# A change to a kernel

A Trainium2 kernel in raw Bass. Each change is traced through the code before it is run; then its result is given, and at the end why.

## The inputs

From the reference program:

~~~python
D_MODEL = 1024
BATCH = 1
SEQ = 512
DEPTH = 1
CHUNK = 64
Q_BLOCK = 128
HEAD_DIM = 64
H_FOX = 8
H_CHK = 8
W_FOX = H_FOX * HEAD_DIM
W_CHK = H_CHK * HEAD_DIM
LEFT_CHUNKS = 8
MAX_REL = 128
N_REL = 2 * MAX_REL + 1
N_BRANCH = 2
D_FF = 4 * D_MODEL
EPS = 1e-6
NEG = -1e30
N_IN = 3 * W_FOX + H_FOX + 3 * W_CHK + N_BRANCH * D_MODEL
SPLITS = tuple(np.cumsum([W_FOX, W_FOX, W_FOX, H_FOX, W_CHK, W_CHK, W_CHK]).tolist())
DEPTH_2 = 2
N_EVEN = (DEPTH_2 + 1) // 2
N_ODD = DEPTH_2 // 2
DN_ALPHA = (2.0 * DEPTH_2) ** 0.25
DN_BETA = (8.0 * DEPTH_2) ** -0.25
LN_EPS = 1e-5
RMS_EPS = 1e-6
GLA_HEADS = 4
GLA_DK = 64
GLA_DV = 128
GLA_GATE_RANK = 16
GLA_TAU = 16.0
GLA_QK = GLA_HEADS * GLA_DK
GLA_V = GLA_HEADS * GLA_DV
GLA_SPLITS = (GLA_QK, GLA_QK, GLA_V, GLA_V, GLA_GATE_RANK)
GLA_IN = sum(GLA_SPLITS)
GLA_OFFSETS = tuple(int(o) for o in np.cumsum(GLA_SPLITS)[:-1])
RW_HEADS = 8
RW_N = 64
RW_W = RW_HEADS * RW_N
RW_DECAY_RANK = 64
RW_A_RANK = 64
RW_GATE_RANK = 160
def setup_inputs(seed=0):
    out = dict(first_inputs(seed))
    for name, value in second_inputs(seed + 1).items():
        if name != "x":
            out[name + "_2"] = value
    return out
def setup_inputs(seed=0):
    import zlib
    import numpy as np
    out = dict(_drawn_inputs(seed))
    spreads = {}
    factors = {'norm1': 7.732,
     'norm2': 3.188,
     'gla_gate_b_2': 7.721,
     'gla_norm_g_2': 8.0,
     'rwkv_w2_2': 2.979,
     'rwkv_a0_2': 8.0,
     'rwkv_k_k_2': 8.0,
     'rwkv_k_a_2': 8.0,
     'rwkv_r_k_2': 3.261,
     'rwkv_ln_g_2': 8.0,
     'rwkv_ln_b_2': 8.0,
     'mla_q_norm_g_2': 8.0,
     'mla_w_q_b_2': 3.131,
     'mla_kv_norm_g_2': 8.0}
    for name, (base, spread) in spreads.items():
        noise = np.random.default_rng([zlib.crc32(name.encode()), seed]).standard_normal(out[name].shape)
        drawn = base * np.exp(spread * noise) if base else spread * noise
        out[name] = __import__('jax').numpy.asarray(drawn.astype(out[name].dtype))
    for name, factor in factors.items():
        out[name] = (out[name] * factor).astype(out[name].dtype)
    return out
~~~

## The kernel

This version passes the check below. Parts that the changes do not touch are left out, as marked.

~~~python
import math
from contextlib import ExitStack
import numpy as np
import concourse.bass as bass
from concourse import mybir
F32 = mybir.dt.float32
F32R = mybir.dt.float32r
BF16 = mybir.dt.bfloat16
I32 = mybir.dt.int32
ACT = mybir.ActivationFunctionType
ALU = mybir.AluOpType
AX = mybir.AxisListType
P = 128
T = 512
D = 1024
KD = D // P
NT = T // P
HD = 64
# ... lines 19 to 28 left out
    def __init__(self, sem):
        self.sem, self.base = sem, 0
    def at(self, n):
        return self.sem, n + self.base
class Chain:
    def __init__(self, eng, signal, before=0):
        self.eng, self.counter, self.before, self.n = eng, signal, before, 0
# ... lines 36 to 40 left out
    def __init__(self, nc, ctx):
        self.nc, self.ctx, self.counters, self.stage_no = nc, ctx, {}, 0
    def sb(self, ctx, name, shape, dtype=F32, side="left"):
        return ctx.enter_context(self.nc.sbuf_tensor(f"{name}_{self.stage_no}", shape, dtype, side=side))
    def alias(self, name, shape, dtype, at):
        return self.nc.alloc_sbuf_tensor_at(f"{name}_{self.stage_no}", shape, dtype, offset=at)
    def ps(self, ctx, name, shape):
        return ctx.enter_context(self.nc.psum_tensor(f"{name}_{self.stage_no}", shape, F32))
    def sig(self, name):
        if name not in self.counters:
            self.counters[name] = Signal(self.ctx.enter_context(self.nc.semaphore(name)))
        return self.counters[name]
    def ended(self, **counts):
        for name, n in counts.items():
            self.counters[name].base += n
        self.stage_no += 1
# ... lines 57 to 61 left out
    nc, ctx = core.nc, core.ctx
    core.x = core.sb(ctx, "x", [P, KD, T])
    core.ident = core.sb(ctx, "ident", [P, P])
    core.ident16 = core.sb(ctx, "ident16", [P, P], BF16)
    core.ones = core.sb(ctx, "ones", [P, P])
    core.mean_ones = core.sb(ctx, "mean_ones", [P, P])
    core.head_ones = core.sb(ctx, "head_ones", [P, P])
    core.centre = core.sb(ctx, "centre", [P, P])
    core.head_ident = core.sb(ctx, "head_ident", [P, HD])
    core.causal_mask = core.sb(ctx, "causal_mask", [P, P], BF16)
    core.chunk_mask = core.sb(ctx, "chunk_mask", [P, P], BF16)
    core.tri = core.sb(ctx, "tri", [P, 3, P])
    core.in_chunk = core.sb(ctx, "in_chunk", [P, CPT, HD])
    core.scan_keep = core.sb(ctx, "scan_keep", [P, T])
    core.pick_pair_head = core.sb(ctx, "pick_pair_head", [P, 4, P])
    core.of_own_chunk = core.sb(ctx, "of_own_chunk", [P, 3, C32])
# ... lines 78 to 88 left out
    places, at = [], 0
# ... lines 90 to 95 left out
    core.places, core.row_tiles = places, -(-at // P)
    core.vec = core.sb(ctx, "vec", [P, core.row_tiles * P])
    core.v = {name: core.vec[:, at:at + n] for name, _, at, n in places}
# ... lines 99 to 139 left out
    core.AH = core.sb(ctx, "act_hi", [P, KD, T], F32R)
    core.AL = core.sb(ctx, "act_lo", [P, KD, T], F32R)
class Span:
    def __init__(self, signal, n):
        self.sem, self.before = signal.sem, signal.base
        signal.base += n
    def at(self, n):
        return self.sem, n + self.before
class Part:
    def __init__(self, g, kt, tiles, pieces, width):
        self.g, self.kt, self.tiles, self.pieces, self.width, self.n = g, kt, tiles, pieces, width, kt * tiles * width
        assert self.n <= KD * P
class Weights:
    LOADS = 3
    def __init__(self, core, ctx):
        self.parts, self.arrivals, self.issued = [], [0] * self.LOADS, 0
        self.raw = [core.sb(ctx, f"w32_{n}", [P, KD * P]) for n in range(self.LOADS)]
        self.landed = [core.sig(f"w_landed{n}") for n in range(self.LOADS)]
        self.hi, self.lo, self.used = core.sig("w_hi_ready"), core.sig("w_lo_ready"), core.sig("w_used")
    def add(self, kt, tiles, pieces, width=P):
# ... lines 160 to 168 left out
        for k0, kt, at, width, src in part.pieces:
# ... lines 170 to 182 left out
    def __init__(self, weights, name, tiles, kt, pieces, group=1):
        self.name, self.tiles, self.kt, self.group = name, tiles, kt, group
        self.parts = [weights.add(kt, min(group, tiles - u), pieces(u)) for u in range(0, tiles, group)]
# ... lines 186 to 192 left out
        last = u % self.group == self.group - 1 or u == self.tiles - 1
        return self.part(u) if k == self.kt - 1 and last else None
    def factors(self, g, s, k):
        (w_hi, w_lo), at = g.split_of(self.part(s.u)), (s.u % self.group * self.kt + k) * P
# ... lines 197 to 199 left out
    def __init__(self, weights, name, kt, pieces, together=1):
        self.name, self.tiles, self.kt, self.group, self.together = name, NT, kt, NT, together
        self.parts = [weights.add(2, 1, pieces(k), T) for k in range(0, kt, 2)]
# ... lines 203 to 213 left out
WHOLE = slice(0, T)
HALVES = (slice(0, T // 2), slice(T // 2, T))
EDGE = 4
class Sub:
    def __init__(self, job, u, cols, group=1):
        self.job, self.u, self.cols, self.group = job, u, cols, group
        self.starts = [job.starts(u, k) if cols.start == 0 else None for k in range(job.kt)]
        self.ends = [job.ends(u, k) if cols.stop == T else None for k in range(job.kt)]
class Gemm:
    BANKS, FEW = 6, 2
    def __init__(self, core, ctx, jobs, norms=(), first_parts=9, slots=5, few_banks=None, bank=None, given=0, few_first=None):
        self.core, self.ctx, self.weights, self.jobs, self.early = core, ctx, core.weights, jobs, first_parts
# ... lines 226 to 229 left out
        self.first, self.end = jobs[0].parts[0].g, jobs[-1].parts[-1].g + 1
        self.subs = []
        tiles = [(j, u) for j in jobs for u in range(j.tiles)]
        starts = {j.name: next(n for n, tile in enumerate(tiles) if tile[0] is j) for j in jobs}
        starts["end"] = len(tiles)
# ... lines 235 to 252 left out
        self.bank = bank or [core.ps(ctx, f"acc{r}", [P, T]) for r in range(self.BANKS)]
        few, before = False, {}
# ... lines 255 to 342 left out
        block = self.ctx.enter_context(self.core.nc.Block())
        @block.sync
        def _(e):
            for hook in hooks:
                hook.sync_first(e)
            w.loads_before(e, self.end + w.LOADS)
        @block.gpsimd
        def _(e):
            for hook in hooks:
                hook.gpsimd_first(e)
            for hook in hooks:
                hook.gpsimd(e)
# ... lines 355 to 414 left out
    def scalar_after(self, e, n):
        return
# ... lines 417 to 432 left out
    def __init__(self, dst, func=None, scale=1.0):
        self.dst, self.func, self.scale = dst, func or ACT.Copy, scale
# ... lines 435 to 451 left out
    def __init__(self, dst, share, shift, first=0):
        self.dst, self.share, self.shift, self.shifted = dst, share, shift, shift.shifted
        self.rest = shift.rest[:, first:first + share.shape[1]]
# ... lines 455 to 465 left out
    def __init__(self, core, ctx, shares, shifted):
        self.shares, self.shifted = shares, shifted
        self.rest = core.sb(ctx, "shift_rest", [P, sum(share.shape[1] for share in shares)])
        self.made = Span(core.sig("shift_made"), 1 + len(shares))
# ... lines 470 to 481 left out
    def __init__(self, core, alpha=1.0, x_ready=always):
        self.x, self.alpha, self.x_ready = core.x, alpha, x_ready
# ... lines 484 to 493 left out
    def __init__(self, r, y, high, low):
        self.r, self.y, self.high, self.low = r, y, high, low
# ... lines 496 to 515 left out
    def __init__(self, gate, y, high, low):
        self.gate, self.y, self.high, self.low = gate, y, high, low
# ... lines 518 to 542 left out
    def __init__(self, gates, y, high, low, gates_ready):
        self.gates, self.y, self.high, self.low, self.gates_ready = gates, y, high, low, gates_ready
# ... lines 545 to 552 left out
        first, second, y = self.gates[:, i, :], self.gates[:, i + KD, :], self.y[:, i % 2, :]
# ... lines 554 to 567 left out
    def __init__(self, core, src, high, low, after=(-1,) * KD):
        self.src, self.high, self.low, self.after = src, high, low, after
        self.hi, self.lo = Span(core.sig("lead_hi"), len(after)), Span(core.sig("lead_lo"), len(after))
    def scalar_after(self, e, n):
        for k, after in enumerate(self.after):
            if after == n:
                e.activation(self.high(k), self.src(k), ACT.Copy).then_inc(self.hi.sem, 1)
    def vector_after(self, e, n):
        for k, after in enumerate(self.after):
# ... lines 577 to 583 left out
    def __init__(self, core, tile, func, after):
        self.tile, self.func, self.after = tile, func, after
        self.done = Span(core.sig("through"), len(after))
    def scalar_after(self, e, n):
        for k, after in enumerate(self.after):
            if after == n:
                e.activation(self.tile(k), self.tile(k), self.func).then_inc(self.done.sem, 1)
# ... lines 591 to 593 left out
    def __init__(self, k, cols, h, after, before):
        self.k, self.cols, self.h, self.after, self.before = k, cols, h, after, before
class Norm(Hook):
    RING, LATE_SQUARES = T * 4, False
    def __init__(self, core, src, n, squares, high=None, low=None, in_place=True, g=None, b=None, eps=0.0, features=D,
                 spans=HALVES, level=(-1, -1), root=(0, 0), scale=(-1, -1), ready=None, readers=(), lane=0, free=None, free_bank=None):
        self.core, self.src, self.n, self.high, self.low, self.in_place = core, src, n, high, low, in_place
        self.g, self.b, self.eps, self.features, self.spans, self.ready = g, b, eps, features, spans, ready
        self.squares, self.level_after, self.root_before = squares, level, root
# ... lines 603 to 635 left out
        bank, at = (self.core.stat_bank[h], T // 2) if self.H == 2 else (self.core.stat_bank[1], 0)
# ... lines 637 to 652 left out
        squares = self.squares_of(q)
# ... lines 654 to 682 left out
        sums, level, at = self.sums_of(h), self.stat_of(h, 0), h * self.quarter
# ... lines 684 to 694 left out
        x, root = self.src(k)[:, self.spans[h]], self.root_of(h)
# ... lines 696 to 749 left out
    def __init__(self, core, mean=(0, 0), centre=(-1, -1), **kinds):
# ... lines 751 to 817 left out
def norm_space(core, ctx, layer_norms=True, at=None, bank=None):
# ... lines 819 to 824 left out
    core.norm_squares = buffer("norm_squares", [P, Norm.RING])
    core.norm_stat = buffer("norm_stat", [P, 2, 3, P])
    if layer_norms:
        core.norm_total = buffer("norm_total", [P, T])
    else:
        core.norm_y = buffer("norm_y", [P, 4, T // 2])
    core.stat_bank = bank or [core.ps(ctx, f"norm_bank{n}", [P, T]) for n in range(2)]
def tile_of(x, at=0):
    return lambda k: x[:, at + k, :]
def operand_of(high, low, at=0):
# ... lines 835 to 1093 left out
    def keep(self, e, t):
        e.wait_ge(*self.turned_x.at(t + 1))
        for half in range(2):
            e.tensor_copy(self.core.x[:, 4 * half:4 * half + 4, t * P:(t + 1) * P],
                          self.raw_banks(t)[half][:, :].rearrange("p (k f) -> p k f", f=P)).then_inc(self.kept_x.sem, 1)
# ... lines 1099 to 1323 left out
class Rope(Hook):
    STEPS = 12
    def __init__(self, core, ctx, A, scratch_at, first):
# ... lines 1327 to 1401 left out
    def table_step(self, e, step):
        ts, stt = e.tensor_scalar, e.scalar_tensor_tensor
        angle, turns, shifted, over = (x[:, :] for x in (self.angle, self.turns, self.shifted, self.over))
# ... lines 1405 to 1431 left out
    def scalar_after(self, e, n):
        if n == self.first + self.STEPS + 1:
            e.wait_ge(*self.made.at(self.STEPS + 1))
            e.activation(self.cosine[:, :], self.shifted[:, :], ACT.Sin).then_inc(self.table.sem, 1)
            e.activation(self.sine[:, :], self.angle[:, :], ACT.Sin, scale=self.sign[:, 0:1]).then_inc(self.table.sem, 1)
class RopeLoad(Hook):
    def __init__(self, rope, free):
        self.rope, self.free = rope, free
# ... lines 1440 to 1442 left out
class RopeFirst(Hook):
    def __init__(self, rope):
        self.rope = rope
    def gpsimd(self, e):
        self.rope.swap(e, 0)
class Results:
    def __init__(self, signal, names):
        self.counter, self.names = signal, list(names)
        self.index = {name: n + 1 for n, name in enumerate(self.names)}
        assert len(self.index) == len(self.names)
        self.marked = 0
    def mark(self, instruction, name):
        assert self.names[self.marked] == name, (self.names[self.marked], name)
        self.marked += 1
        instruction.then_inc(self.counter.sem, 1)
    def at(self, name, it=0, ahead=0):
        return self.counter.at(it * len(self.names) + (ahead * len(self.names) + self.index[name]))
    def before(self, it):
        return self.counter.at(it * len(self.names))
class Named(Span):
    def __init__(self, signal, names):
        super().__init__(signal, len(names))
        self.index, self.marked = {name: n + 1 for n, name in enumerate(names)}, 0
    def mark(self, instruction, name):
        self.marked += 1
        assert self.index[name] == self.marked, (name, self.marked)
        instruction.then_inc(self.sem, 1)
    def of(self, name):
        return self.at(self.index[name])
GLA_HEADS, GLA_RANK, GLA_EXP = 4, 16, 40.0
class Gla(Hook):
    STEP, SPACING = 9.0, 2.5
    def __init__(self, core, ctx, A, first, at, tiles, bank):
# ... lines 1476 to 1492 left out
        pairs, tiles, steps = range(2), range(NT), range(NT + 2)
        each = lambda m, now, names: [f"{s}{m}" for s in names] if 0 <= m < NT else []
# ... lines 1495 to 1515 left out
    def gpsimd(self, e):
        e.wait_ge(*self.free)
        e.dma_start(self.w2[:, :], self.weights).then_inc(self.loaded.sem, 16)
# ... lines 1519 to 1543 left out
    def low_rank_gates(self, e):
        e.wait_ge(*self.loaded.at(16))
# ... lines 1546 to 1550 left out
    def turn_keys(self, e, p):
        e.wait_ge(*self.dve.of(f"kx{p}"))
# ... lines 1553 to 1567 left out
    def updates(self, e, t):
        e.wait_ge(*self.values_there)
        for p in range(2):
            e.wait_ge(*self.pool.of(f"kx{p}{t}"))
            if t:
                e.wait_ge(*self.dve.of(f"S{p}_{4 * t}"))
# ... lines 1574 to 1632 left out
    def decay_sums(self, e, p):
# ... lines 1634 to 1638 left out
        e.wait_ge(*dve.of(f"scan{p}"))
# ... lines 1640 to 1667 left out
    def states(self, e, t):
        for n in range(4 * t + 1, min(4 * t + 5, NCH)):
            for p in range(2):
                e.wait_ge(*self.pe.of(f"U{p}{t}"))
                e.wait_ge(*self.dve.of(f"S{p}_{n - 1}"))
# ... lines 1673 to 1676 left out
    def normalize(self, e, t):
        dve, heads = self.dve, lambda ap: ap.rearrange("p (h f) -> p h f", h=GLA_HEADS)
        total, var, inverse, root = (self.stat[:, t, n, :] for n in range(4))
        e.wait_ge(*self.act.of(f"squareb{t}"))
        dve.mark(e.tensor_reduce(total, heads(self.square[:, :]), AX.X, ALU.add), f"sum{t}")
        e.wait_ge(*dve.of(f"sum{t}"))
# ... lines 1683 to 1686 left out
        if t:
            e.wait_ge(*self.pe.of(f"Y{t - 1}"))
# ... lines 1689 to 1692 left out
        e.wait_ge(*self.act.of(f"root{t}"))
        dve.mark(e.tensor_tensor(heads(self.y[:, :]), heads(self.y[:, :]), spread(root, P, 2), ALU.mult), f"normed{t}")
    def keep(self, e, t):
        e.wait_ge(*self.pe.of(f"Y{t}"))
# ... lines 1697 to 1735 left out
    def roots(self, e, t):
        act = self.act
        e.wait_ge(*self.pe.of(f"O{t}"))
        if t:
            e.wait_ge(*self.dve.of(f"sum{t - 1}"))
        for j in range(2):
            act.mark(e.activation(self.of_half(self.square[:, :], j), self.bank[4 + j][:, 0:2 * P].rearrange("p (h f) -> p h f", h=2),
                                  ACT.Square), f"square{'ab'[j]}{t}")
# ... lines 1744 to 1754 stand in the diff
        for dst, src in ((self.wa[0:HD, :], w2), (self.wa[HD:P, :], a2), (self.g2[:, :], g2[0:P]),
# ... lines 1756 to 1836 stand in the diff
        last_w = core.sb(c, "rw_last_w", [P, PAIRS4, NCH])
# ... lines 1838 to 1848 left out
        block = c.enter_context(nc.Block())
        def bank_of(name):
            return bank[number[name] % BANKS]
        def tiles4(name):
            return bank_of(name)[:, :].rearrange("p (t f) -> p t f", t=NT)
        def own(name, n=0, width=1):
            return bank_of(name)[:, n * P:(n + width) * P].rearrange("p (t w f) -> p t w f", t=NT, f=C32)
        def of_chunks(parts, p, ch):
            return parts[ch // 2][:, p, ch % 2 * NT * HD:(ch % 2 + 1) * NT * HD]
        def taker(name):
            s, p = name.split(".")
            if s[:2] == "MT":
# ... lines 1861 to 1870 stand in the diff
            def decays(p):
                e.wait_ge(*dve.of(f"scan.{p}"))
                pool.mark(e.tensor_tensor(cx[:, :], cw[:, :], decay[:, p, :], ALU.subtract), f"cx.{p}")
            def keys(p):
                e.wait_ge(*dve.of(f"kx.{p}"))
                e.wait_ge(*act.of(f"En.{p}"))
                if p >= 2:
                    e.wait_ge(*pe.of(f"TV.{p - 2}"))
                pool.mark(e.tensor_tensor(kh[p % 2][:, :], k2, En[:, :], ALU.mult), f"kh.{p}")
            def decayed(p):
                e.wait_ge(*dve.of(f"Q.{p}"))
# ... lines 1882 to 1884 left out
                for ch in range(CPT):
                    first = 0 if ch else 1
                    g = of_chunks(G, p, ch).rearrange("p (t k) -> p t k", k=HD)[:, first:, :]
                    e.wait_ge(*dve.of(f"G{ch}.{p}"))
                    last = e.tensor_tensor(g, g, spread(last_w[:, p, CPT * first + ch - 1:NCH - 1:CPT], HD, 2), ALU.mult)
                pool.mark(last, f"G_decayed.{p}")
            def gates(p):
                out = o[:, o_at + p, :]
# ... lines 1893 to 1909 stand in the diff
            def free(name):
# ... lines 1911 to 1913 left out
            def fill(name, emit, *needs):
                free(name)
                for need in needs:
                    e.wait_ge(*need)
                pe.mark(emit(bank_of(name)), name)
# ... lines 1919 to 1927 left out
            def over_chunks(lhsT, rhs, width):
                def emit(b):
# ... lines 1930 to 1948 left out
            def turn(src):
                def emit(b):
                    for t in range(NT):
                        last = e.transpose(b[:, t * P:(t + 1) * P], src[:, t * P:(t + 1) * P], core.ident[:, :])
                    return last
                return emit
            def norm_sums(p):
                if p:
                    e.wait_ge(*dve.of(f"BONUS.{p - 1}"))
                e.wait_ge(*act.of(f"sq.{p}"))
# ... lines 1959 to 1962 left out
            def norm_roots(p):
                e.wait_ge(*act.of(f"root.{p}"))
# ... lines 1965 to 1967 left out
                pe.mark(last, f"ROOT.{p}")
# ... lines 1969 to 1974 stand in the diff
                    free(f"MT{j}.{p}")
                a, b = ar[p % 2][:, 0, :], bh[p % 2]
# ... lines 1977 to 1986 left out
            def level(p, power):
                for j in J:
# ... lines 1989 to 1993 left out
                    both = TX[power.bit_length() % 2 ^ 1]
# ... lines 1995 to 2014 left out
            def begin(p):
                fill(f"TA.{p}", turn(ar[p % 2][:, 0, :]))
                fill(f"TB.{p}", turn(bh[p % 2]))
                e.wait_ge(*dve.of(f"rh.{p}"))
                score_both("BA", p, bh[p % 2])
                e.wait_ge(*pool.of(f"kh.{p}"))
                score_both("KAa", p, kh[p % 2])
            def keys(p):
                score_both("KAb", p, kh[p % 2])
                fill(f"TK.{p}", turn(kh[p % 2]))
                fill(f"TV.{p}", turn(rw[:, 8 + p, :]))
            def values(p):
                e.wait_ge(*act.of(f"TV.{p}"))
                for j in J:
                    def emit(b):
                        for t in range(NT):
                            last = e.matmul(b[:, t * HD:(t + 1) * HD], ka[j][:, t, 0, :], tok_v[:, t, HD * j:HD * j + HD],
                                            start=True, stop=True)
                        return last
# ... lines 2034 to 2038 left out
            def queries(p):
                def emit(b):
# ... lines 2041 to 2052 left out
            def outputs(p):
                def emit(b):
# ... lines 2055 to 2062 left out
            def step(pair):
                tail, chain, ahead = pair(0), pair(1), pair(2)
# ... lines 2065 to 2074 left out
                if ahead is not None:
                    norm_sums(ahead)
                if tail is not None:
                    values(tail)
# ... lines 2079 to 2084 stand in the diff
                if tail is not None:
                    queries(tail)
                if ahead is not None:
                    norm_roots(ahead)
# ... lines 2089 to 2093 left out
                    additions(tail)
                if ahead is not None:
# ... lines 2096 to 2118 stand in the diff
                dve.mark(e.reciprocal(norm[:, 1, :], norm[:, 0, :]), f"inverse.{p}")
            def keys(p):
                e.wait_ge(*pe.of(f"ROOT.{p}"))
                dve.mark(tt(kk, kk, ready_bank[:, :], ALU.mult), f"kk.{p}")
                e.wait_ge(*act.of(f"Ex.{p}"))
                e.wait_ge(*dve.of(f"kk.{p}"))
# ... lines 2125 to 2128 left out
                e.wait_ge(*act.of(f"En.{p}"))
                e.wait_ge(*dve.of(f"bb.{p}"))
                dve.mark(tt(bh[p % 2][:, :], kk, En[:, :], ALU.mult), f"bh.{p}")
            def queries(p):
# ... lines 2133 to 2135 left out
                e.wait_ge(*pe.of(f"BONUS.{p}"))
                dve.mark(tt(o[:, o_at + p, :], ready_bank[:, :], rw[:, 8 + p, :], ALU.mult), f"BONUS.{p}")
            def matrices(p):
                for j in J:
                    TX = TXs[p % 2][j]
# ... lines 2141 to 2143 left out
                for j in J:
                    TX = TXs[p % 2][j]
                    e.wait_ge(*dve.of(f"T{j}.{p}"))
                    dve.mark(tt(TX[1][:, :, 1, :], TX[0][:, :, 0, :], spread(ident, NT), ALU.add), f"X1{j}.{p}")
            def squares(p):
                for j in J:
                    e.wait_ge(*pe.of(f"T2{j}.{p}"))
                    dve.mark(e.tensor_copy(TXs[p % 2][j][1][:, :, 0, :], own(f"T2{j}.{p}")[:, :, 0, :]), f"T2{j}.{p}")
# ... lines 2152 to 2176 left out
            def keep_queries(p):
                e.wait_ge(*pe.of(f"Q.{p}"))
# ... lines 2179 to 2186 left out
            def step(pair):
                tail, chain, ahead = pair(0), pair(1), pair(2)
# ... lines 2189 to 2193 left out
                if chain is not None:
                    squares(chain)
# ... lines 2196 to 2209 stand in the diff
                if tail is not None:
                    keep_queries(tail)
                if ahead is not None:
                    keys(ahead)
                if tail is not None:
                    keep_transitions(tail)
                if chain is not None:
# ... lines 2217 to 2222 stand in the diff
            def keep(name, dst, src):
                e.wait_ge(*pe.of(name))
                act.mark(e.activation(dst, src, ACT.Copy), name)
            def powers(p, power, dst):
# ... lines 2227 to 2232 stand in the diff
                e.wait_ge(*dve.of(f"kk0.{p}"))
                act.mark(e.activation(t_sq[:, :], kk, ACT.Square), f"sq.{p}")
            def exponentials(p):
                if p:
# ... lines 2237 to 2246 stand in the diff
            def begin(p):
                e.wait_ge(*pe.of(f"TA.{p}"))
                e.activation(av[0][:, :, 0:HD], tiles4(f"TA.{p}")[:, :, 0:HD], ACT.Copy)
                keep(f"TA.{p}", av[1][:, :, 0:HD], tiles4(f"TA.{p}")[:, :, HD:P])
                keep(f"TB.{p}", tok_b[:, :, :], tiles4(f"TB.{p}"))
            def keys(p):
                keep(f"TK.{p}", tok_k[:, :, :], tiles4(f"TK.{p}"))
                keep(f"TV.{p}", tok_v[:, :, :], tiles4(f"TV.{p}"))
# ... lines 2255 to 2264 left out
            def step(pair):
                tail, chain, ahead = pair(0), pair(1), pair(2)
# ... lines 2267 to 2278 left out
                if ahead is not None:
                    exponentials(ahead)
# ... lines 2281 to 2286 stand in the diff
                if ahead is not None:
# ... lines 2288 to 2293 stand in the diff
    CENTRE, VAR, ROOT = (0.75, 1.75, 2.75, 3.75), (1.25, 2.25, 3.25, 4.25), (3.5, 4.0, 4.75, 5.5)
    def __init__(self, core, o, y, q, G, S, gate, squares, stat, early, bank):
        self.core, self.o, self.y, self.q, self.G, self.S, self.gate = core, o, y, q, G, S, gate
        self.squares, self.stat, self.early = squares, stat, early
# ... lines 2298 to 2321 left out
    def pairs(self, bank):
        return bank[:, :].rearrange("p (n f) -> p n f", n=4)
    def steps(self, n):
# ... lines 2325 to 2355 left out
    def tensor(self, e, a, b):
# ... lines 2357 to 2364 left out
        for t in range(NT):
            if a <= self.VAR[t] < b:
                e.wait_ge(*self.act.of(f"sq{t}"))
# ... lines 2368 to 2373 left out
        for t in range(NT):
            if a <= self.ROOT[t] < b:
                e.wait_ge(*self.act.of(f"root{t}"))
# ... lines 2377 to 2386 left out
    def add_outputs(self, e, t):
        cols = slice(0 if t else C32, P)
        y = self.tile(self.y, t)[:, :, cols]
        e.wait_ge(*self.pe.of(f"Y{CPT * t + CPT - 1}"))
# ... lines 2391 to 2397 left out
    def finish(self, e, t):
        y, out = self.tile(self.y, t), self.o[:, 4:8, t * P:(t + 1) * P]
        e.wait_ge(*self.pe.of(f"root{t}"))
# ... lines 2401 to 2406 left out
    def low(self, e, t):
# ... lines 2408 to 2476 left out
    def root(self, e, t):
        e.wait_ge(*self.dve.of(f"inverse{t}"))
        self.act.mark(e.activation(self.stat_of(2, t), self.stat_of(1, t), ACT.Sqrt), f"root{t}")
# ... lines 2480 to 2483 left out
    def scalar_after(self, e, n):
        if n == -1:
            self.g.split_high(e, self.part(0))
            for k in range(4):
                self.act.mark(e.activation(self.core.AH[:, k, :], self.o[:, k, :], ACT.Copy), f"lead{k}")
# ... lines 2489 to 2522 left out
class Early(Keep):
    def __init__(self, states, alpha):
        super().__init__(lambda u: states.early[:, u % 2, :], scale=1.0 / alpha)
        self.states = states
# ... lines 2527 to 2530 left out
def output_stage(core, src, out):
    nc = core.nc
    with ExitStack() as c:
# ... lines 2534 to 2536 left out
        block = c.enter_context(nc.Block())
# ... lines 2538 to 2540 left out
        def _(e):
# ... lines 2542 to 2549 left out
        def _(e):
            for n, (t, h) in enumerate(halves):
# ... lines 2552 to 2554 left out
                e.activation(rows[:, t % 2, h * T:(h + 1) * T], bank[n % 4][:, :], ACT.Copy).then_inc(copied.sem, 1)
        @block.sync
        def _(e):
# ... lines 2558 to 2564 left out
MLA_H, MLA_Q, MLA_KV, ROPE = 16, 768, 256, 32
# ... lines 2566 to 2568 left out
def plan(core, A):
    w, jobs = core.weights, core.jobs
    w_in, fox = A["w_in"][0], 3 * 4 * P
    chk, gate = fox + 8, fox + 8 + 3 * 4 * P
    def add(name, tiles, kt, pieces, group=1):
        jobs[name] = Job(w, name, tiles, kt, pieces, group)
    def heads(view, kt, tile, first, width, group=1):
        each = P // width
# ... lines 2577 to 2630 left out
def first_attentions(core, ctx, A, scratch, o, o_at, wide, wide_at):
# ... lines 2632 to 2676 left out
    first, second = g.start_of(J["chk_q"]), g.start_of(J["gates"])
# ... lines 2678 to 2683 left out
def mix_and_ffn(core, ctx, A, o, o_at, wide, wide_at):
# ... lines 2685 to 2710 left out
        J[f"up{c}"].bind(act, lambda e, s, k: norm2.wait(e, s, k), ReluSquared(r, y, tile_of(hid_hi), tile_of(hid_lo)))
        J[f"down{c}"].bind(operand_of(hid_hi, hid_lo), hidden_ready(J[f"up{c}"]), Residual(core))
# ... lines 2713 to 2719 stand in the diff
    J["glr"].bind(act, normed, Keep(tile_of(wide, 15)))
    J["gla_qk"].bind(act, normed, Keep(tile_of(wide, 8)))
    J["gla_v"].bind(act, always, Keep(tile_of(v)))
    J["gla_gate"].bind(act, always, Keep(tile_of(gate)))
    J["rw"].bind(act, always, KeepShifted(tile_of(wide), core.v["mu"], shift))
# ... lines 2725 to 2730 left out
    final = rms_between(core, g, "glr", J["down3"], core.v["final"], True)
    there = lambda name, u: g.act_of(g.last_sub(J[name], u))
# ... lines 2733 to 2738 stand in the diff
class SwigluFfn:
    def __init__(self, core, ctx, layer, o, hid_hi, hid_lo, mixed=None):
# ... lines 2741 to 2771 left out
def even_out_to_mla(core, ctx, A, o):
# ... lines 2773 to 2785 left out
    decay, rate, gate, G_second = core.recurrent
# ... lines 2787 to 2809 left out
    scale = (HD + ROPE) ** -0.5
# ... lines 2811 to 2889 left out
def recurrence(core, o):
    rw = core.wide
    with ExitStack() as r:
        at = core.nc.sbuf_base
        activations(core, r)
# ... lines 2895 to 2901 stand in the diff
    with ExitStack() as p:
        even_out_to_mla(core, p, A, o)
    core.free_wide.close()
    with ExitStack() as p:
        activations(core, p)
        odd_out(core, p, o)
def transformer_program(nc, A, out):
    with ExitStack() as ctx:
        core = Core(nc, ctx)
        scratch = nc.dram_tensor("rel_scratch", (8, EXTENDED), F32, kind="Internal").ap()
# ... lines 2912 to 2934 left out
~~~

## The check

Each version is built for the chip and then run in the instruction-level simulator with its race detector on. The run must end, and the outputs must be finite and agree with the reference within bounds. A version can fail by a data race, a semaphore race, a deadlock, NaN or inf, wrong values, a read of memory that it has not written, or a refusal by the build. The simulator fills memory that was never written with NaN and refuses most reads of bytes that still belong to an earlier tile.

## Change 1, to the kernel above

~~~diff
--- before.py
+++ after.py
@@ -1744,11 +1744,16 @@
         e.wait_ge(*self.dve.of(f"inverse{t}"))
         act.mark(e.activation(self.stat[:, t, 3, :], self.stat[:, t, 2, :], ACT.Sqrt), f"root{t}")
 class LowRank(Hook):
-    def __init__(self, core, A, at):
+    def __init__(self, core, ctx, A, at):
+        self.core, self.end = core, at + 3 * T * 4
+        self.warm, self.warmed = core.sb(ctx, "rw_warm", [P, 1]), Span(core.sig("rwp_warmed"), 1)
         self.wa, self.g2 = (core.alias(s, [P, T], F32, at + n * T * 4) for n, s in enumerate(("rw_wa", "rw_g2")))
         self.g2_tail = core.alias("rw_g2_tail", [32, T], F32, at + 2 * T * 4)
         self.sources = A["rwkv_w2_2"][0], A["rwkv_a2_2"][0], A["rwkv_g2_2"][0]
         self.loaded = Span(core.sig("rwp_loaded"), 64)
+    def scalar_after(self, e, n):
+        if n == self.last - 1:
+            e.activation(self.warm[:, :], self.core.ones[:, 0:1], ACT.Tanh).then_inc(self.warmed.sem, 1)
     def gpsimd(self, e):
         w2, a2, g2 = self.sources
         e.wait_ge(*self.free)
@@ -1756,81 +1761,47 @@
                          (self.g2_tail[:, :], g2[P:P + 32])):
             e.dma_start(dst, src).then_inc(self.loaded.sem, 16)
 RW_DECAY, RW_GN_EPS = 0.6065306597126334, 64e-5
-def rwkv_prepare_stage(core, rw, decay, rate, gate):
-    nc = core.nc
-    pairs = range(4)
-    dve_names = [f"decay{p}" for p in pairs]
-    act_names = ["tanh", "low_a", "sig13", "sig14"] + [f"{s}{p}" for p in pairs for s in ("w", "a", "g")]
-    pe_names = [f"{s}{p}" for p in pairs for s in ("W", "A", "G")]
-    with ExitStack() as c:
-        wa, g2, g2_tail, loaded = core.low_rank.wa, core.low_rank.g2, core.low_rank.g2_tail, core.low_rank.loaded
-        low = core.sb(c, "low_rank", [P, 3, T])
-        bank = [core.ps(c, f"rwp_bank{n}", [P, T]) for n in range(6)]
-        dve, act, pe = (Results(core.sig(f"rwp_{s}"), n) for s, n in
-                        (("dve", dve_names), ("act", act_names), ("pe", pe_names)))
-        block = c.enter_context(nc.Block())
-        @block.vector
-        def _(e):
-            for p in pairs:
-                e.wait_ge(*act.at(f"w{p}"))
-                dve.mark(e.tensor_scalar(decay[:, p, :], decay[:, p, :], -RW_DECAY, None, ALU.mult), f"decay{p}")
-        @block.scalar
-        def _(e):
-            act.mark(e.activation(low[0:HD, 0, :], rw[0:HD, 12, :], ACT.Tanh), "tanh")
-            act.mark(e.activation(low[HD:P, 0, :], rw[HD:P, 12, :], ACT.Copy), "low_a")
-            act.mark(e.activation(low[:, 1, :], rw[:, 13, :], ACT.Sigmoid), "sig13")
-            act.mark(e.activation(low[0:32, 2, :], rw[96:P, 14, :], ACT.Sigmoid), "sig14")
-            for p in pairs:
-                b = 3 * (p % 2)
-                e.wait_ge(*pe.at(f"W{p}"))
-                act.mark(e.activation(decay[:, p, :], bank[b][:, :], ACT.Sigmoid, bias=core.v["w0"][:, p:p + 1]), f"w{p}")
-                e.wait_ge(*pe.at(f"A{p}"))
-                act.mark(e.activation(rate[:, p, :], bank[b + 1][:, :], ACT.Sigmoid, bias=core.v["a0"][:, p:p + 1]), f"a{p}")
-                e.wait_ge(*pe.at(f"G{p}"))
-                act.mark(e.activation(gate[:, p, :], bank[b + 2][:, :], ACT.Copy), f"g{p}")
-        @block.tensor
-        def _(e):
-            e.wait_ge(*loaded.at(64))
-            e.wait_ge(*act.at("sig14"))
-            for p in pairs:
-                cols, b = slice(p * P, (p + 1) * P), 3 * (p % 2)
-                if p >= 2:
-                    e.wait_ge(*act.at(f"g{p - 2}"))
-                pe.mark(e.matmul(bank[b][:, :], wa[0:HD, cols], low[0:HD, 0, :], start=True, stop=True), f"W{p}")
-                pe.mark(e.matmul(bank[b + 1][:, :], wa[HD:P, cols], low[HD:P, 0, :], start=True, stop=True), f"A{p}")
-                e.matmul(bank[b + 2][:, :], g2[:, cols], low[:, 1, :], start=True, stop=False)
-                pe.mark(e.matmul(bank[b + 2][:, :], g2_tail[:, cols], low[0:32, 2, :], start=False, stop=True), f"G{p}")
-    core.ended(rwp_dve=len(dve_names), rwp_act=len(act_names), rwp_pe=len(pe_names))
 def rwkv_chunks_stage(core, rw, decay, rate, gate, o, o_at, G, F, at):
     nc = core.nc
     J, PAIRS4 = range(2), 4
     both = lambda *names: [f"{s}{j}" for j in J for s in names]
     each = lambda s: [f"{s}{ch}" for ch in range(CPT)]
-    def in_order(*pieces):
-        return [f"{name}.{n + ahead}" for n in range(-2, PAIRS4) for ahead, names in pieces if 0 <= n + ahead < PAIRS4
-                for name in names]
+    def in_order(*pieces, first=(), second=()):
+        steps = [[f"{name}.{n + ahead}" for ahead, names in pieces if 0 <= n + ahead < PAIRS4 for name in names]
+                 for n in range(-1, PAIRS4)]
+        return list(first) + steps[0] + list(second) + sum(steps[1:], [])
+    low_of = lambda *pairs: [f"{s}.{p}" for p in pairs for s in ("LW", "LA")]
     pe_names = in_order((1, ["MT0", "MT1"]), (0, ["TA", "TB"] + both("BA") + both("KAa")), (1, both("M2", "T2")),
                         (0, both("KAb") + ["TK", "TV"]), (1, both("M4", "TX4")), (2, ["NORM"]), (0, both("AV")),
-                        (1, both("M8", "TX8")), (0, both("P")), (1, both("M16", "X8")), (0, ["Q"]), (2, ["ROOT"]),
-                        (0, each("G")), (1, both("X16")), (0, each("F")), (2, ["BONUS"]), (0, ["Y"]))
+                        (1, both("M8", "TX8")), (0, ["LG"] + both("P")), (1, both("M16", "X8")), (0, ["Q"]), (2, ["ROOT"]),
+                        (0, each("G")), (1, both("X16")), (0, each("F")), (2, ["BONUS"]), (0, ["Y"]),
+                        first=low_of(0, 1) + ["NORM.0", "ROOT.0", "BONUS.0"], second=low_of(2, 3))
     dve_names = in_order((1, both("M", "T") + both("X1")), (0, both("BA") + both("KAa")), (1, both("T2")), (0, both("KAb")),
                          (2, ["kk0", "t"]), (1, both("T4", "X2")), (2, ["kx", "scan"]), (1, both("T8", "X4")),
                          (2, ["last", "NORM", "inverse"]), (1, both("X8")), (0, ["Q"]), (2, ["kk", "ah", "bb", "bh"]),
-                         (0, each("G")), (1, both("X16")), (2, ["rk", "rh", "BONUS"]))
+                         (0, each("G")), (1, both("X16")), (2, ["rk", "rh", "BONUS"]),
+                         first=["low_a"] + [f"{s}.0" for s in ("kk0", "NORM", "inverse", "scan", "t", "kx", "last", "kk", "ah",
+                                                               "bb", "bh", "rk", "rh", "BONUS")])
     act_names = in_order((0, ["TA", "TB"]), (1, both("M2")), (0, ["TK", "TV"]), (2, ["sq"]), (1, both("M4")), (0, both("AV")),
-                         (2, ["Ew", "En", "Ex"]), (1, both("M8")), (0, both("P")), (1, both("M16")), (2, ["root"]),
-                         (0, each("F") + ["Y"]))
-    pool_names = in_order((1, ["shifted", "gated", "gate"]), (2, ["cx", "kh"]), (0, ["q_decayed", "G_decayed"]))
+                         (2, ["Ew", "En", "Ex"]), (1, both("M8")), (0, ["LG"] + both("P")), (1, both("M16")), (2, ["root"]),
+                         (0, each("F") + ["Y"]),
+                         first=["tanh", "sq.0"] + low_of(0, 1) + [f"{s}.0" for s in ("root", "Ew", "En", "Ex")],
+                         second=["sig13", "sig14"] + low_of(2, 3))
+    pool_names = in_order((2, ["cx", "kh"]), (0, ["shifted", "gated", "gate", "q_decayed", "G_decayed"]),
+                          first=["cx.0", "kh.0"])
     fills = [name for name in pe_names if name.split(".")[0] not in ("NORM", "ROOT", "BONUS")]
     number = {name: n for n, name in enumerate(fills)}
     BANKS = 7
     with ExitStack() as c:
+        core.sb(c, "rw_low_rank_gap", [P, (core.low_rank.end - core.nc.sbuf_base) // 4])
         def here(name, shape):
             nonlocal at
             at += math.prod(shape[1:]) * 4
             return core.alias(name, shape, F32, at - math.prod(shape[1:]) * 4)
         cw, cx, En, Ew, t_sq = (here(f"rw_{s}", [P, T]) for s in ("cw", "cx", "En", "Ew", "sq"))
-        kk, k2 = rw[:, 12, :], rw[:, 13, :]
+        kk, k2 = (core.sb(c, f"rw_{s}", [P, T])[:, :] for s in ("kk", "k2"))
+        low = core.sb(c, "rw_low", [P, 3, T])
+        wa, g2, g2_tail, loaded = core.low_rank.wa, core.low_rank.g2, core.low_rank.g2_tail, core.low_rank.loaded
         bh, kh = ([here(f"rw_{s}{n}", [P, T]) for n in range(2)] for s in ("bh", "kh"))
         ar = [here(f"rw_ar{n}", [P, 2, T]) for n in range(2)]
         norm = core.sb(c, "rw_norm", [P, 3, P])
@@ -1861,10 +1832,10 @@
                 return dve.of(f"T{s[2:]}.{p}")
             if s[:2] == "TX":
                 return dve.of(f"X{int(s[2]) // 2}{s[3:]}.{p}")
-            by_act = s[0] in "MFPY" or s[:2] in ("TA", "TB", "TK", "TV", "AV")
+            by_act = s[0] in "LMFPY" or s[:2] in ("TA", "TB", "TK", "TV", "AV")
             return (act if by_act else dve).of(name)
         def over_steps(step):
-            for n in range(-2, PAIRS4):
+            for n in range(-1, PAIRS4):
                 step(lambda ahead: n + ahead if 0 <= n + ahead < PAIRS4 else None)
         @block.gpsimd
         def _(e):
@@ -1893,17 +1864,19 @@
                 e.wait_ge(*dve.of(f"BONUS.{p}"))
                 pool.mark(e.tensor_scalar(out, out, core.v["rln_b"][:, p:p + 1], None, ALU.add), f"shifted.{p}")
                 e.wait_ge(*pool.of(f"shifted.{p}"))
+                e.wait_ge(*act.of(f"LG.{p}"))
                 pool.mark(e.tensor_tensor(out, out, gate[:, p, :], ALU.mult), f"gated.{p}")
                 e.wait_ge(*pool.of(f"gated.{p}"))
                 pool.mark(e.tensor_scalar(gate[:, p, :], gate[:, p, :], core.v["rln_g"][:, p:p + 1], None, ALU.mult), f"gate.{p}")
             def step(pair):
-                if pair(1) is not None:
-                    gates(pair(1))
                 if pair(2) is not None:
                     decays(pair(2))
                     keys(pair(2))
                 if pair(0) is not None:
+                    gates(pair(0))
                     decayed(pair(0))
+            decays(0)
+            keys(0)
             over_steps(step)
         @block.tensor
         def _(e):
@@ -1969,6 +1942,16 @@
             def bonus_sums(p):
                 e.wait_ge(*dve.of(f"rk.{p}"))
                 pe.mark(e.matmul(ready_bank[:, :], core.head_ones[:, :], t_sq[:, :], start=True, stop=True), f"BONUS.{p}")
+            def rates(p):
+                for s, rows in (("LW", slice(0, HD)), ("LA", slice(HD, P))):
+                    fill(f"{s}.{p}", lambda b: e.matmul(b[:, :], wa[rows, p * P:(p + 1) * P], low[rows, 0, :],
+                                                        start=True, stop=True))
+            def gates(p):
+                cols = slice(p * P, (p + 1) * P)
+                def emit(b):
+                    e.matmul(b[:, :], g2[:, cols], low[:, 1, :], start=True, stop=False)
+                    return e.matmul(b[:, :], g2_tail[:, cols], low[0:32, 2, :], start=False, stop=True)
+                fill(f"LG.{p}", emit, act.of("sig14"))
             def chunk_products(p):
                 e.wait_ge(*dve.of(f"bh.{p}"))
                 for j in J:
@@ -2079,6 +2062,7 @@
                 if chain is not None:
                     level(chain, 4)
                 if tail is not None:
+                    gates(tail)
                     solve(tail)
                 if chain is not None:
                     level(chain, 8)
@@ -2096,23 +2080,39 @@
                     bonus_sums(ahead)
                 if tail is not None:
                     outputs(tail)
+                else:
+                    rates(2)
+                    rates(3)
+            e.wait_ge(*loaded.at(64))
+            e.wait_ge(*act.of("tanh"))
+            e.wait_ge(*dve.of("low_a"))
+            rates(0)
+            rates(1)
+            norm_sums(0)
+            norm_roots(0)
+            bonus_sums(0)
             over_steps(step)
         @block.vector
         def _(e):
             tt, ts, stt = e.tensor_tensor, e.tensor_scalar, e.scalar_tensor_tensor
             mask_T, mask_M, ident = (core.of_own_chunk[:, n, :] for n in range(3))
-            def key_products(p):
+            def keys_alone(p):
                 dve.mark(ts(kk, rw[:, 4 + p, :], core.v["k_k"][:, p:p + 1], None, ALU.mult), f"kk0.{p}")
+            def key_rates(p):
+                e.wait_ge(*act.of(f"LA.{p}"))
                 if p:
                     e.wait_ge(*pool.of(f"kh.{p - 1}"))
                 dve.mark(ts(k2, rate[:, p, :], -1.0, core.v["k_a"][:, p:p + 1], ALU.add, ALU.mult), f"t.{p}")
-            def decays(p):
+            def key_products(p):
                 e.wait_ge(*dve.of(f"t.{p}"))
                 dve.mark(stt(out=k2, in0=k2, scalar=1.0, in1=rw[:, 4 + p, :], op0=ALU.add, op1=ALU.mult), f"kx.{p}")
+            def decays(p):
+                e.wait_ge(*act.of(f"LW.{p}"))
                 dve.mark(e.tensor_tensor_scan(cw[:, :], core.scan_keep[:, :], decay[:, p, :], 0.0, ALU.mult, ALU.add), f"scan.{p}")
-            def key_norm(p):
+            def last_decays(p):
                 e.wait_ge(*act.of(f"Ew.{p}"))
                 dve.mark(e.tensor_copy(last_w[:, p, :], Ew[:, C32 - 1:T:C32]), f"last.{p}")
+            def key_norm(p):
                 e.wait_ge(*pe.of(f"NORM.{p}"))
                 dve.mark(ts(norm[:, 0, :], ready_bank[:, 0:P], 1e-24, None, ALU.max), f"NORM.{p}")
                 e.wait_ge(*dve.of(f"NORM.{p}"))
@@ -2196,14 +2196,17 @@
                 if tail is not None:
                     key_masks(tail, 1)
                 if ahead is not None:
-                    key_products(ahead)
+                    keys_alone(ahead)
+                    key_rates(ahead)
                 if chain is not None:
                     level(chain, 2)
                 if ahead is not None:
+                    key_products(ahead)
                     decays(ahead)
                 if chain is not None:
                     level(chain, 4)
                 if ahead is not None:
+                    last_decays(ahead)
                     key_norm(ahead)
                 if chain is not None:
                     last_levels(chain, 8)
@@ -2217,6 +2220,15 @@
                     last_levels(chain, 16)
                 if ahead is not None:
                     queries(ahead)
+            dve.mark(e.tensor_copy(low[HD:P, 0, :], rw[HD:P, 12, :]), "low_a")
+            keys_alone(0)
+            key_norm(0)
+            decays(0)
+            key_rates(0)
+            key_products(0)
+            last_decays(0)
+            keys(0)
+            queries(0)
             over_steps(step)
         @block.scalar
         def _(e):
@@ -2227,6 +2239,11 @@
                 for j in J:
                     name = f"M{power}{j}.{p}"
                     keep(name, Ms[j][dst][:, :, :], own(name)[:, :, 0, :])
+            def rates(p):
+                for s, dst, bias in (("LW", decay, "w0"), ("LA", rate, "a0")):
+                    e.wait_ge(*pe.of(f"{s}.{p}"))
+                    act.mark(e.activation(dst[:, p, :], bank_of(f"{s}.{p}")[:, :], ACT.Sigmoid, bias=core.v[bias][:, p:p + 1]),
+                             f"{s}.{p}")
             def squares(p):
                 if p:
                     e.wait_ge(*pe.of(f"BONUS.{p - 1}"))
@@ -2237,10 +2254,10 @@
                     e.wait_ge(*dve.of(f"rh.{p - 1}"))
                     e.wait_ge(*pool.of(f"kh.{p - 1}"))
                 e.wait_ge(*dve.of(f"scan.{p}"))
-                act.mark(e.activation(Ew[:, :], cw[:, :], ACT.Exp), f"Ew.{p}")
-                act.mark(e.activation(En[:, :], cw[:, :], ACT.Exp, scale=-1.0), f"En.{p}")
+                act.mark(e.activation(Ew[:, :], cw[:, :], ACT.Exp, scale=-RW_DECAY), f"Ew.{p}")
+                act.mark(e.activation(En[:, :], cw[:, :], ACT.Exp, scale=RW_DECAY), f"En.{p}")
                 e.wait_ge(*pool.of(f"cx.{p}"))
-                act.mark(e.activation(cx[:, :], cx[:, :], ACT.Exp), f"Ex.{p}")
+                act.mark(e.activation(cx[:, :], cx[:, :], ACT.Exp, scale=-RW_DECAY), f"Ex.{p}")
             def root(p):
                 e.wait_ge(*dve.of(f"inverse.{p}"))
                 act.mark(e.activation(norm[:, 2, :], norm[:, 1, :], ACT.Sqrt), f"root.{p}")
@@ -2281,6 +2298,7 @@
                 if chain is not None:
                     powers(chain, 8, 1)
                 if tail is not None:
+                    keep(f"LG.{tail}", gate[:, tail, :], bank_of(f"LG.{tail}")[:, :])
                     solutions(tail)
                 if chain is not None:
                     powers(chain, 16, 0)
@@ -2288,6 +2306,17 @@
                     root(ahead)
                 if tail is not None:
                     finish(tail)
+                else:
+                    act.mark(e.activation(low[:, 1, :], rw[:, 13, :], ACT.Sigmoid), "sig13")
+                    act.mark(e.activation(low[0:32, 2, :], rw[96:P, 14, :], ACT.Sigmoid), "sig14")
+                    rates(2)
+                    rates(3)
+            act.mark(e.activation(low[0:HD, 0, :], rw[0:HD, 12, :], ACT.Tanh), "tanh")
+            squares(0)
+            rates(0)
+            rates(1)
+            root(0)
+            exponentials(0)
             over_steps(step)
 class States(Hook):
     ROOM = 3
@@ -2713,7 +2742,7 @@
     v = core.alias("gla_v", [P, NT, T], F32, hid_at + 5 * 2 * T * 4)
     gate_at = nc.sbuf_base
     gate = core.sb(ctx, "gla_gate", [P, NT, T])
-    core.low_rank = LowRank(core, A, gate_at)
+    core.low_rank = LowRank(core, ctx, A, gate_at)
     shift = Shift(core, ctx, (core.v["mu"], core.v["mu_tail"]), core.alias("shifted", [P, 2, T], F32, tmp_at + 2 * T * 4))
     def normed(e, s, k):
         final.wait(e, s, k)
@@ -2733,6 +2762,7 @@
     gla = Gla(core, ctx, A, g.start_of(J["gla_v"]), (hid_at, tmp_at, o_at + 4 * T * 4, wide_at + 12 * T * 4),
               (tile_of(wide, 8), tile_of(wide, 10), wide[:, 15, :], v, gate, o), bank[2:8])
     gla.ready(g.dve_of(g.last_sub(J["branch"], 2 * KD - 1)), final, there("glr", 0), there("gla_qk", 3), there("gla_v", NT - 1), there("gla_gate", NT - 1))
+    core.low_rank.last = len(g.subs) - 1
     core.low_rank.free = gla.dve.of(f"yb{NT - 1}")
     g.run(lead, sigmoids, norm2, final, shift, gla, core.low_rank)
     core.stage_no += 1
@@ -2895,7 +2925,7 @@
         core.recurrent_at = core.nc.sbuf_base
         core.recurrent = decay, rate, gate, G_second = [core.sb(r, f"rw_{s}", [P, 4, T]) for s in
                                                         ("decay", "rate", "gate", "G_second")]
-        rwkv_prepare_stage(core, rw, decay, rate, gate)
+        core.stage_no += 1
         rwkv_chunks_stage(core, rw, decay, rate, gate, o, 4, [rw[:, 8:12, :], G_second], [rw[:, 4:8, :], rate], at)
 def second_block(core, A, o):
     recurrence(core, o)
~~~

### Trace

1. The diff, hunk by hunk.
 - `LowRank` takes `ctx`. It gains `self.end`, a `[P, 1]` tile `rw_warm`, a semaphore `rwp_warmed` and a `scalar_after` that issues one Tanh.
 - `rwkv_prepare_stage` goes, with its block, its 6 banks and its `rwp_dve/act/pe` counters.
 - The name lists gain `first` and `second`, LW/LA/LG entries, and n from -1.
 - In SBUF a gap tile is new, `kk` and `k2` leave `rw[:, 12:14]`, and `low` is `[P, 3, T]`.
 - `taker` treats L as read by the scalar engine.
 - GpSimd: `gates` moves to the tail and waits LG. Tensor: `rates` and `gates`. Vector: `key_products` and `decays` are split, with a prologue. Scalar: `rates`, exps scaled by `RW_DECAY`, a prologue.
 - Callers: `LowRank(core, ctx, ...)`, `low_rank.last`, `stage_no += 1`.

2. Do the marks follow the lists, given that `Named.mark` asserts the order?
 - PE prologue: LW.0 LA.0 LW.1 LA.1, then NORM.0, ROOT.0, BONUS.0, as in `first`. At n=-1 tail is None, so `rates(2)`, `rates(3)` come after `bonus_sums(1)`, which is where `second` stands. LG.p lies between `level(chain, 4)` (M8, TX8) and `solve` (P), as listed.
 - Vector prologue: low_a, kk0, NORM, inverse, scan, t, kx, last, kk..bh, rk, rh, BONUS. The list agrees. In a step: kk0, t, level 2, kx, scan, level 4, last, NORM, inverse. It agrees.
 - Scalar: tanh, sq.0, four rates, root.0, Ew, En, Ex; then sig13, sig14 and rates 2 and 3 at the end of n=-1; LG before P.
 - GpSimd: cx.0, kh.0; then per step cx, kh, shifted, gated, gate, q_decayed, G_decayed.
 No assertion falls on the printed lines.

3. Does the prologue deadlock?
 - PE waits loaded 64, tanh and low_a, all early. NORM.0 needs sq.0, and sq.0 needs kk0.0, the second vector operation.
 - `root(0)` on scalar comes after the four rates, which need only PE's first fills. inverse.0 needs NORM.0, and ROOT.0 needs root.0.
 - scan.0 needs LW.0, t.0 needs LA.0. last.0 waits Ew.0, which scalar issues after root.0 and scan.0. Ex.0 waits cx.0, which waits scan.0.
 - kk.0 waits ROOT.0, and BONUS.0 on PE waits rk.0. kh.0 needs kx.0 and En.0.
 Every wait points backward, so the prologue ends.

4. Do the seven rotating banks still free without a cycle? Fill numbers: LW.0..LA.1 are 0-3, MT 4-5, M2/T2 6-9, M4/TX4 10-13, M8/TX8 14-17, M16/X8 18-21, X16 22-23, LW.2..LA.3 24-27.
 - LW.2 (24) takes the bank of 17, TX81.0, whose taker is dve X41.0. LA.2 to LA.3 take 18, 19, 20, all consumed in the same step. MT0.1 (28) takes 21, MT1.1 takes X160, and TB.1's neighbour at 31 takes LW.2, whose taker is act LW.2 at the end of n=-1.
 - In a middle step LG shifts its followers. P0's seventh predecessor is AV0 (act), P1's AV1, X81's TX81 (dve X4), Q's LG (act), G0's P0, G3's X80 (dve X8, before Q on vector), F0's Q, Y's G3. Each taker is earlier on its engine than anything that waits on that PE fill.
 - Last step, no chain: LG follows KAa1, P0 KAb0, Q TK, G3 LG. These also come earlier.
 With `s[0] in "LMFPY"` each L bank is guarded by the scalar read that empties it, so no bank collision follows either.

5. Do rewritten buffers race in n=-1, where pair 0 is chained and pair 1 is ahead?
 - cw: scan.1 follows last.0 and bh.0 (which waited Ew.0 and En.0), and kh.0 (whose count includes cx.0).
 - cx: cx.1 waits scan.1, after ah.0 in the vector count.
 - k2: t.1 waits kh.0. kk: its readers are the scalar square, before ROOT.0, and vector itself.
 - t_sq: sq.1 waits BONUS.0 on PE. Ew and En: `exponentials(1)` waits rh.0 and kh.0.
 - norm: inverse.1 follows the vector wait on ROOT.0, which waited root.0; root.1 follows NORM.1, after ROOT.0 on PE. ready_bank: `norm_sums(1)` waits dve BONUS.0.
 Each pair is ordered by a semaphore, so nothing rests on issue order alone.

6. Have all outputs of the removed block a writer before their reader?
 - decay: LW.p is awaited by vector's scan, and GpSimd's cx reads it behind scan.p.
 - rate: LA.p precedes t.p. LA.3 is at n=-1, and F.0, which reuses `rate[:, 0]`, is at n=0 on scalar, after pair 0's keys.
 - gate: LG.p is awaited by `gated.p`. `shifted.p` needs BONUS.p, a step or more earlier.
 - low: rows 0-63 by tanh, 64-127 by low_a, both awaited. PE's LG waits sig14, whose count includes sig13. `loaded.at(64)` is awaited once, before every use of wa and g2.
 The row groups of wa and low start together at 0 and 64, as the Trainium skill's TensorE page requires for tile positions. ScalarE and VectorE read PSUM, GpSimd reads only SBUF. That is legal under the PSUM page.

7. Are the values the same? The factor -0.6065 was applied to decay; the scan now sums the bare sigmoid, and `scale=-RW_DECAY` for Ew and Ex and `scale=RW_DECAY` for En restore it. The scan is linear, its resets use `scan_keep`, and cx is a difference of unscaled terms. Equal apart from rounding.

8. Are late weights overwritten? g2 and g2_tail now live into step 3. The gap tile runs from `sbuf_base` to `low_rank.end`, so later `sb` tiles start above them. The `here` aliases lie from `at`, below the recurrent tiles: 26 KiB listed, in the 32 KiB of activations. G_second, formerly idle while g2 was live, is now written then. The old `low` began right after G_second and overlapped nothing in the passing code, so the weights lie either above it or below it. The gap needs `end` not below `sbuf_base`; mix_and_ffn's allocations are left out, but `gate_at` there follows the hidden and temporary buffers. The space total cannot be formed: kk, k2 and low add 10 KiB plus the gap.

9. Is `rw[:, 13:15]` intact until the end of n=-1? `kk` and `k2` have moved away from 12 and 13. G uses slots 8-11, F slots 4-7. Lines 1838 to 1848 are left out; no printed line writes slot 14.

10. Is the warm-up sound? `ones` is initialised at setup, the tile is never read, `last` is set before `g.run`, and nobody waits on `rwp_warmed`. `stage_no += 1` keeps tensor names distinct. Closed.

11. Forecast. Orders, banks, waits and values close. The riskiest new access is PE's late read of g2 in LG.1 to LG.3, closed by the `rw_low_rank_gap` tile and `loaded.at(64)`. The remaining doubt is the unseen space total, a build refusal if it fails. The version is expected to pass.

Verdict before the run: it passes the check (chance of passing: 80 in 100).

### Result

The version passed the check. It also gave the right result on a Trainium2 chip.

## Why change 1 passed

A near version deadlocked:

~~~text
DeadlockException: Deadlock detected!
simulate(): machine quiescent with 20 timeline(s) still parked — deadlock:
  core 0 I-10115: parked on SemWait { wait: SyncWait { sync_type: semaphore, id: 176, ant_name: Some("rw_act"), wait_mode: sem_ge_imm, wait_value: Some(44), wait_reg: None }, receive_overhead_ns: 12 }
  core 0 I-12015: parked on SemWait { wait: SyncWait { sync_type: semaphore, id: 177, ant_name: Some("rw_pe"), wait_mode: sem_ge_imm, wait_value: Some(66), wait_reg: None }, receive_overhead_ns: 11 }
[cut]
~~~

From that version to this one:

~~~diff
--- before.py
+++ after.py
@@ -1788,5 +1788,5 @@
                          first=["tanh", "sq.0"] + low_of(0, 1) + [f"{s}.0" for s in ("root", "Ew", "En", "Ex")],
                          second=["sig13", "sig14"] + low_of(2, 3))
-    pool_names = in_order((0, ["shifted", "gated", "gate"]), (2, ["cx", "kh"]), (0, ["q_decayed", "G_decayed"]),
+    pool_names = in_order((2, ["cx", "kh"]), (0, ["shifted", "gated", "gate", "q_decayed", "G_decayed"]),
                           first=["cx.0", "kh.0"])
     fills = [name for name in pe_names if name.split(".")[0] not in ("NORM", "ROOT", "BONUS")]
@@ -1870,10 +1870,9 @@
                 pool.mark(e.tensor_scalar(gate[:, p, :], gate[:, p, :], core.v["rln_g"][:, p:p + 1], None, ALU.mult), f"gate.{p}")
             def step(pair):
-                if pair(0) is not None:
-                    gates(pair(0))
                 if pair(2) is not None:
                     decays(pair(2))
                     keys(pair(2))
                 if pair(0) is not None:
+                    gates(pair(0))
                     decayed(pair(0))
             decays(0)
~~~

The easiest place to break was Pool's order inside a step, because gating, in the same step as a later pair's decays, now waits for the scalar engine.

`gates(p)` now has `e.wait_ge(*act.of(f"LG.{p}"))`. In a scalar step, LG.p stands after Ew, En and Ex of pair p+2, and Ex waits `pool.of(f"cx.{p}")` for that pair. In this version `decays(pair(2))` and `keys(pair(2))` come before `gates(pair(0))`, so cx.2 is issued before Pool waits for LG.0.

The near version called `gates(pair(0))` first. At n=0 Pool then waited for LG.0 (scalar count 46), while scalar waited at Ex.2 (count 43) for cx.2, which was behind that wait in Pool's queue.

The printed waits fit, with counts recounted from the lists at base 0. `rw_act` 44 is M80.1, the mark after Ex.2; its waiter is likely PE, which needs it for M160.1. `rw_pe` 66 is X80.1; its waiter is likely vector. Both are downstream victims; the Pool and scalar lines are likely among those cut.

The deciding rule comes from the code: no engine may wait in program order for a result that needs a later instruction of its own queue. The message confirms the deadlock.

The trace in hindsight. The forecast was right, but no step tested the place that decided it. Step 2 lists Pool's order only for the assertions, step 3 clears only the prologue, and step 4 only the bank takers. The wait chain LG.0, Ex.2, cx.2 at n=0 was never walked, and step 11 names the late g2 read as riskiest.

Step 4 has one false label, "TB.1's neighbour at 31": fill 31 is TB.0, and 31 - 7 = 24 is LW.2. Its other fill numbers recount correctly. Step 1 also leaves out a split on vector: `key_norm` is split too (`last_decays` comes out of it).

Steps 8 and 9 rested on left-out lines (the space total and lines 1838 to 1848). The pass settles the build's space and shows no fault from slot 14.

To carry over. When a change adds a cross-engine wait to an in-order queue, walk a middle step of the software pipeline and check that what the wait needs does not depend on an instruction standing later in the same queue.
